# A change to a kernel

A Trainium2 kernel in raw Bass. Each change is traced through the code before it is run; then its result is given, and at the end why.

## The inputs

From the reference program:

~~~python
D_MODEL = 1024
BATCH = 1
SEQ = 256
DEPTH = 1
DEC_BATCH = 1
DEC_SEQ = 512
PAST_LEN = 128
HEAD_DIM = 64
N_Q_HEADS = 8
N_KV_HEADS = 2
GQA_GROUP = N_Q_HEADS // N_KV_HEADS
ATTN_WIDTH = N_Q_HEADS * HEAD_DIM
KV_WIDTH = N_KV_HEADS * HEAD_DIM
WINDOW = 128
BLOCK = 128
ROPE_DIM = HEAD_DIM // 4
ROPE_THETA = 500000.0
HYENA_WIDTH = D_MODEL // 2
HYENA_ORDER = 2
SHORT_CONV = 3
FILTER_EMB = 33
FILTER_HIDDEN = 64
N_DIRS = 2
FILTER_OUT = N_DIRS * HYENA_ORDER * HYENA_WIDTH
DECAY_PCT_SHORT = 0.3
DECAY_PCT_LONG = 1.5
DECAY_TARGET = 1e-2
DECAY_SHIFT = 0.05
D_FF = 4 * D_MODEL
NORM_EPS = 1e-6
Q_END = ATTN_WIDTH
K_END = Q_END + KV_WIDTH
V_END = K_END + KV_WIDTH
HY_END = V_END + (HYENA_ORDER + 1) * HYENA_WIDTH
IN_PROJ_WIDTH = HY_END + 2 * D_MODEL
NEG_INF = -1e30
kernel_name = 'hybrid_swa_hyena_adaln_encoder'
~~~

The reference program's inputs, by name, type and shape:

~~~text
x_prompt: float32 [1, 256, 1024]
x_sample: float32 [1, 512, 1024]
c_prompt: float32 [1, 1024]
c_sample: float32 [1, 1024]
w_ada: float32 [1, 1024, 6144]
b_ada: float32 [1, 6144]
norm1_g: float32 [1, 1024]
w_in: float32 [1, 1024, 4352]
attn_sink: float32 [1, 8]
conv_w: float32 [1, 3, 1536]
conv_b: float32 [1, 1536]
filt_w1: float32 [1, 33, 64]
filt_b1: float32 [1, 64]
filt_freq1: float32 [1, 64]
filt_w2: float32 [1, 64, 64]
filt_b2: float32 [1, 64]
filt_freq2: float32 [1, 64]
filt_w3: float32 [1, 64, 2048]
hyena_bias: float32 [1, 2, 512]
w_attn_o: float32 [1, 512, 1024]
w_hyena_o: float32 [1, 512, 1024]
w_out: float32 [1, 1024, 1024]
norm2_g: float32 [1, 1024]
w_up: float32 [1, 1024, 4096]
w_down: float32 [1, 4096, 1024]
w_ada_final: float32 [1024, 2048]
b_ada_final: float32 [2048]
final_g: float32 [1024]
~~~

## The kernel

This version passes the check below. Parts that the changes do not touch are left out, as marked.

~~~python
from contextlib import ExitStack
import concourse.bass as bass
from concourse import mybir
F32 = mybir.dt.float32
F32R = mybir.dt.float32r
ALU = mybir.AluOpType
ACT = mybir.ActivationFunctionType
P = 128
D = 1024
KD = D // P
TS, TP = 512, 256
T = TS + TP
NTB = T // P
GROUPS = ((0, TS), (TS, TP))
HD = 64
NJ = 4
QKV = 768
HY0 = QKV
HW = 512
GATE0 = HY0 + 3 * HW
DFF = 4 * D
NCH = DFF // D
EPS = 1e-6
PI = 3.141592653589793
TWO_PI_A = 6.28125
TWO_PI_B = 0.0019350051879882812
TWO_PI_C = 2 * PI - TWO_PI_A - TWO_PI_B
MAGIC = 12582912.0
T_Q, T_K, T_V, T_HY, T_GATE, T_MERGE, T_OUT, T_MLP = 0, 4, 5, 6, 18, 34, 42, 50
A_MERGE, A_OUT, A_MLP = 34, 50, 58
MOD_N = 64
MOD_A = 16
SH1, SC1, G1, SH2, SC2, G2, SHF, SCF = (8 * i for i in range(8))
V_C, V_N1, V_N2, V_NF, V_HB, V_BA, V_CB, V_N = 0, 16, 24, 32, 40, 48, 112, 124
UNITS = ((0, 0, 2), (0, 2, 2), (1, 0, 4))
STEPS = [(u, r) for r in range(2) for u in range(3)]
ATT = [(qb, kv) for qb in range(NTB) for kv in range(2)]
STAGES = {t: [] for t in range(T_MERGE)}
for _n in range(len(ATT)):
    STAGES[T_HY + 2 + _n].append(("values", _n))
for _n in range(len(ATT)):
    STAGES[T_HY + 1 + _n].append(("scores", _n))
for _n in range(len(STEPS)):
    STAGES[T_GATE + 1 + 2 * _n].insert(1 if _n == 0 else 0, ("turn", _n))
    STAGES[T_GATE + 2 + 2 * _n].append(("forward", _n))
    STAGES[T_GATE + 3 + 2 * _n].append(("inverse", _n))
MOD_BATCH = [(3 * b, min(3, MOD_A - 3 * b)) for b in range(6)]
for _t in range(T_GATE):
    MOD_BATCH.append((sum(MOD_BATCH[-1]), 2 if _t < T_HY else 3))
assert sum(MOD_BATCH[-1]) == MOD_N
MB_A = 6
MOD_ENDS = [m + n for m, n in MOD_BATCH[:MB_A]]
def att_keys(qb):
    lo, hi = (0, 4) if qb < 4 else (4, 6)
    first, last = max(qb - 1, lo), min(qb + 1, hi - 1)
    return first, last - first + 1, P * (first - qb + 1)
def program(nc, a, out_p, out_s):
    with ExitStack() as ctx:
        def sem(name):
            return ctx.enter_context(nc.semaphore(name))
        def region(*layouts, keep=None):
            got = []
            for layout in layouts[:-1]:
                with ExitStack() as e:
                    got.append([e.enter_context(nc.sbuf_tensor(*t)) for t in layout])
            got.append([ctx.enter_context(nc.sbuf_tensor(*t)) for t in layouts[-1]])
            return got
        def sb(name, shape, dt=F32):
            return ctx.enter_context(nc.sbuf_tensor(name, shape, dt))
        raw = [sb(f"w_raw{i}", [P, KD, P]) for i in range(2)]
        whi = [sb(f"w_hi{i}", [P, KD, P], F32R) for i in range(2)]
        wlo = [sb(f"w_lo{i}", [P, KD, P], F32R) for i in range(2)]
        (w3, w3eo, ftab, dec, taps), (act,) = region(
            [("filt_w3", [64, 2048], F32), ("filt_w3eo", [64, 2, 1024], F32), ("filt_tab", [P, 4, 2, 256], F32),
             ("filt_decay", [P, 4, 512], F32), ("filt_taps", [P, 2, 4, 512], F32)],
            [("act_hilo", [P, 2, KD, T], F32R)])
        ((zh, fa, fb, fk, h1, fout, sqA, accA, rstdA, tnA, hfA, vrow, vrow2),
         (cos, sin, rt, vtmp, S, PT, _, mask, rot),
         (gst, tabFp, tabIp, _, tabI, spec, tabF, cm), (hid,)) = region(
            [("filt_zh", [64, T], F32), ("filt_arg", [64, T], F32), ("filt_red", [64, T], F32),
             ("filt_turn", [64, T], F32), ("filt_h1", [64, T], F32), ("filt_out", [P, 2, 2, 512], F32),
             ("n0_sq", [P, T], F32), ("n0_acc", [P, T], F32), ("n0_rstd", [P, T], F32),
             ("n0_t", [P, 2, T], F32), ("n0_h", [P, 2, T], F32), ("vec_rows", [P, P], F32),
             ("conv_rows", [36, P], F32)],
            [("rope_cos", [P, T], F32), ("rope_sin", [P, T], F32), ("rope_rot", [P, T], F32),
             ("v_tmp", [P, T], F32), ("att_s", [P, 2, NJ, 384], F32), ("att_pT", [P, 2, 3, NJ * P], F32),
             ("r2_gap1", [P, 2560], F32), ("mask", [P, 384], F32), ("rope_perm", [P, P], F32)],
            [("gates_out", [P, 2, T], F32), ("dft_fwd_p", [P, 4, P], F32), ("dft_inv_p", [P, 4, P], F32),
             ("r2_gap2", [P, 512], F32), ("dft_inv", [P, 4, 2, 256], F32), ("hy_spec", [P, 2, 2, 4, 256], F32),
             ("dft_fwd", [P, 4, 2, 256], F32), ("hy_cross", [P, 1024], F32)],
            [("hidden_hilo", [P, 2, KD, T], F32R)])
        (mrawB, mhiB, mloB), (eo, eoT, Y, yeo, yfull), (xT,) = region(
            [("mod_rawB", [P, 2, KD, P], F32), ("mod_hiB", [P, 2, KD, P], F32R), ("mod_loB", [P, 2, KD, P], F32R)],
            [("hy_fold", [P, 1024], F32), ("hy_foldT", [P, 1024], F32), ("hy_prod", [P, 4, 2, 256], F32),
             ("hy_halves", [P, 1024], F32), ("hy_y", [P, 1024], F32)],
            [("xT", [P, KD, T], F32)])
        ((mrawA, mhiA, mloA, xnat, ftab_p, dec_p), (xv, qk, V), (_, gin),
         (tmp, sqB, accB, rstdB, tnB, hfB, onat)) = region(
            [("mod_rawA", [P, 2, KD, P], F32), ("mod_hiA", [P, 2, KD, P], F32R), ("mod_loA", [P, 2, KD, P], F32R),
             ("x_rows", [P, NTB, D], F32), ("filt_tab_p", [P, 4, P], F32), ("filt_decay_p", [P, 2, 512], F32)],
            [("hy_xv", [P, 12, T], F32), ("qk", [P, 5, T], F32), ("v_rows", [P, NTB, P], F32)],
            [("r4_gap", [P, 4 * T], F32), ("gates_in", [P, 2, 2, T], F32)],
            [("ev_tmp", [P, 3, T], F32), ("n_sq", [P, T], F32), ("n_acc", [P, T], F32), ("n_rstd", [P, T], F32),
             ("n_t", [P, 2, T], F32), ("n_h", [P, 2, T], F32), ("y_rows", [P, NTB, D], F32)])
        NB = [(sqA, accA, rstdA, tnA, hfA), (sqB, accB, rstdB, tnB, hfB), (sqB, accB, rstdB, tnB, hfB)]
        ident = sb("ident", [P, P])
        ones = sb("ones", [P, P])
        cst = sb("c_hilo", [P, KD, 66], F32R)
        sel = sb("mod_sel", [4, 2])
        mrow = sb("mod_rows", [4, 3 * P])
        vT = sb("vecT", [P, V_N])
        cwT = sb("conv_wT", [P, 36])
        csig = sb("c_sig", [P, 16])
        cact = sb("c_act", [P, 16])
        modT = sb("modT", [P, 64, 2])
        asc = sb("norm_scale", [P, 3, KD, 2])
        fE = sb("filt_even", [P, 512])
        fw1 = sb("filt_w1", [33, 64])
        fw2 = sb("filt_w2", [64, 64])
        fv = sb("filt_vec", [64, 4])
        sink = sb("sink", [P, 8])
        mx = sb("att_max", [P, 2, NJ])
        nmx = sb("att_negmax", [P, 2, NJ])
        sd = sb("att_sinkd", [P, 2, NJ])
        es = sb("att_sinke", [P, 2, NJ])
        den = sb("att_den", [P, 2, NJ])
        rden = sb("att_rden", [P, 2, NJ])
        epsc = sb("eps", [P, 1])
        acc_ps = ctx.enter_context(nc.psum_tensor("acc_ps", [P, 2, 1024], F32))
        wk = ctx.enter_context(nc.psum_tensor("wk", [P, 2048], F32))
        xT_d = nc.dram_tensor("xT_spill", [P, KD * T], F32).ap()
        gate_d = nc.dram_tensor("gate_spill", [P, 16 * T], F32).ap().rearrange("p (i n) -> p i n", n=T)
        spec_d = [nc.dram_tensor(f"spec{g}", [2, 2, P, (4, 2)[g] * 512], F32).ap() for g in range(2)]
        landed = [sem(f"w_landed{i}") for i in range(2)]
        hi_done, lo_done = sem("w_hi_done"), sem("w_lo_done")
        acc_ready = sem("acc_ready")
        acc_free = [sem(f"acc_free{i}") for i in range(2)]
        ld_vec, ld_z, ld_filt, ld_filt2, ld_rope, ld_tab, ld_x2 = (
            sem(n) for n in ("ld_vec", "ld_z", "ld_filt", "ld_filt2", "ld_rope", "ld_tab", "ld_xback"))
        ld_x = [sem(f"ld_x{i}") for i in range(NTB)]
        ld_mod = [sem(f"ld_mod{i}") for i in range(2)]
        ld_spec = [sem(f"ld_spec{i}") for i in range(2)]
        ld_gate = [sem(f"ld_gate{i}") for i in range(2)]
# ... lines 144 to 154 left out
        mod_used, mod_done, asc_done = sem("mod_used"), sem("mod_done"), sem("asc_done")
        n_sq, n_acc, n_ps, n_std, n_rstd, n_t, n_hf, n_hi, n_lo = (
            sem(n) for n in ("n_sq", "n_acc", "n_ps", "n_std", "n_rstd", "n_t", "n_hf", "n_hi", "n_lo"))
        cv_mid, cv_part = sem("cv_mid"), sem("cv_part")
        rot_ready, rope_step, rope_done = sem("rot_ready"), sem("rope_step"), sem("rope_done")
# ... lines 160 to 172 left out
        def uses_to(t):
            if not isinstance(t, int) or t >= T_OUT:
                return t + A_OUT - T_OUT + 1
            return t + 1 if t < T_MERGE else A_MERGE + 2 * (t - T_MERGE) + 2
        n_dma = [2 if T_Q <= t < T_K else 3 if T_MERGE <= t < T_OUT else 1 for t in range(T_MLP)]
        landed_at = [16 * sum(n_dma[t % 2:t + 1:2]) for t in range(T_MLP)]
# ... lines 179 to 188 left out
        for g in range(2):
            for r in range(2):
                FU += [(g, r, 0, e, mp) for e in range(2) for mp in range(2 - g)]
                tap_end[g, r] = len(FU)
                FU += [(g, r, 1, pq, kt) for pq in range(2) for kt in range(2 - g)]
                spec_end[g, r] = len(FU)
        bank_of, bank_reader = {}, []
        p_first = [sum(att_keys(q)[1] for q, _ in ATT[:n]) for n in range(len(ATT))]
        for t in range(T_MERGE):
            for kind, n in STAGES[t]:
                bank_of[kind, n] = len(bank_reader)
                if kind == "scores":
                    bank_reader += [(s_max, NJ * n + j + 1) for j in range(NJ)]
                elif kind == "values":
                    bank_reader += [(p_copied, p_first[n] + kb + 1) for kb in range(att_keys(ATT[n][0])[1])]
                    bank_reader += [(o_copied, n + 1)]
                elif kind == "turn":
                    bank_reader += [(turn_copied, 2 * n + e + 1) for e in range(2)]
                elif kind == "forward":
                    bank_reader += [(prod_done, 4 * n + b + 1) for b in range(4)]
                else:
                    bank_reader += [(inv_copied, 2 * n + e + 1) for e in range(2)]
        def bank(kind, n, i):
            return 512 * ((bank_of[kind, n] + i) % 3)
        def mod_bufs(mt):
            return (mrawA, mhiA, mloA) if mt < MOD_A else (mrawB, mhiB, mloB)
        block = ctx.enter_context(nc.Block())
        @block.sync
        def _(sp):
# ... lines 218 to 238 left out
            def mod_load(mt):
                if mt >= 2:
                    sp.wait_ge(m_hi, mt - 1)
                    sp.wait_ge(m_lo, mt - 1)
                src = w_ada[:, :, P * mt:P * mt + P] if mt < 48 else w_adaf[:, :, P * (mt - 48):P * (mt - 47)]
                sp.dma_start(mod_bufs(mt)[0][:, mt % 2], src).then_inc(ld_mod[mt % 2], 16)
# ... lines 245 to 258 left out
            for mt in range(MOD_A, MOD_A + 2):
                mod_load(mt)
            sp.wait_ge(n_lo, KD)
            sp.wait_ge(f_stored[0], 16 * 6)
            sp.wait_ge(f_stored[1], 16 * 6)
# ... lines 264 to 266 left out
            for t in range(2, T_MERGE + 2):
# ... lines 268 to 272 left out
                if t == 10:
                    sp.wait_ge(v_rows, 1)
                    for dst, name in ((tabF, "t_fwd_s"), (tabFp, "t_fwd_p"), (tabIp, "t_inv_p")):
                        sp.dma_start(dst[:], a[name]).then_inc(ld_tab, 16)
                if t >= 21 and t % 2:
                    n = (t - 21) // 2 + 1
                    if n == 1:
                        sp.wait_ge(o_copied, len(ATT))
                        sp.dma_start(tabI[:], a["t_inv_s"]).then_inc(ld_tab, 16)
                    for n in ((0, 1) if n == 1 else (n,)):
                        if n >= len(STEPS):
                            continue
                        u, rr = STEPS[n]
# ... lines 286 to 294 left out
            weights(T_MERGE + 3)
            sp.wait_ge(z_done, len(STEPS))
            sp.dma_start(xT[:].rearrange("p k n -> p (k n)"), xT_d).then_inc(ld_x2, 16)
            for t in range(T_MERGE + 4, T_MLP):
# ... lines 299 to 320 left out
        def _(pool):
# ... lines 322 to 333 left out
            e = 0
            for f, (g, r, kind, pq, kt) in enumerate(FU):
                if kind == 1:
                    pool.wait_ge(f_free, f + 1)
                    dst = spec_d[g][r, pq].rearrange("p (s k n) -> p s k n", s=2, n=512)[:, :, kt, :]
# ... lines 339 to 358 left out
            def unfold(n):
                u, r = STEPS[n]
                g, ct0, nct = UNITS[u]
                L = GROUPS[g][1]
                y4 = yeo[:].rearrange("p (c e n) -> p c e n", e=2, n=L // 2)
                full = yfull[:].rearrange("p (c n) -> p c n", n=L)
                pool.wait_ge(inv_copied, 2 * n + 2)
                if n >= 1:
                    pool.wait_ge(z_done, n)
                pool.tensor_tensor(full[:, :, 0:L // 2], y4[:, :, 0, :], y4[:, :, 1, :], ALU.add)
                pool.tensor_tensor(full[:, :, ::-1][:, :, 0:L // 2], y4[:, :, 0, :], y4[:, :, 1, :],
                                   ALU.subtract).then_inc(y_done, 1)
            fold(0)
            for n in range(len(STEPS)):
                if n + 1 < len(STEPS):
                    fold(n + 1)
                unfold(n)
        @block.tensor
        def _(pe):
            def gemm_k(slot, s, k, kw, src, first, last):
                for i, (w, x) in enumerate(((whi[s], 0), (whi[s], 1), (wlo[s], 0))):
                    for c0, L in GROUPS:
                        mm = pe.matmul(acc_ps[:, slot, c0:c0 + L], w[:, kw, :], src[:, x, k, c0:c0 + L],
                                       start=(first and i == 0), stop=(last and i == 2))
                return mm
            def gemm(t, src, parts=None, k_waits=()):
                s = t % 2
                pe.wait_ge(hi_done, t + 1)
                pe.wait_ge(lo_done, t + 1)
                parts = parts or [(t, range(KD))]
                for a_i, ks in parts:
                    if a_i >= 2:
                        pe.wait_ge(acc_free[a_i % 2], a_i // 2)
                    for k in ks:
                        for sm, base in k_waits:
                            pe.wait_ge(sm, base + k)
                        mm = gemm_k(a_i % 2, s, k, k, src, k == ks[0], k == ks[-1])
                    if ks[-1] != KD - 1:
                        mm.then_inc(acc_ready, 1)
                mm.then_inc(acc_ready, 1)
            def mod_tile(b, i):
                mt = MOD_BATCH[b][0] + i
                _, mhi, mlo = mod_bufs(mt)
                pe.wait_ge(m_hi, mt + 1)
                pe.wait_ge(m_lo, mt + 1)
                if i == 0 and b >= 1:
                    pe.wait_ge(mod_done, b)
                o = wk[0:66, 1536 + P * i:1536 + P * i + P]
                for k in range(KD):
                    pe.matmul(o, cst[:, k, :], mhi[:, mt % 2, k, :], start=(k == 0), stop=False)
                    mm = pe.matmul(o, cst[:, k, :], mlo[:, mt % 2, k, :], start=False, stop=(k == KD - 1))
                mm.then_inc(mod_used, 1)
            def mod_sum(b):
                pe.wait_ge(m_row, b + 1)
                for i in range(MOD_BATCH[b][1]):
                    mm = pe.matmul(wk[:, 1920 + 2 * i:1920 + 2 * i + 2], mrow[:, P * i:P * i + P], sel[:],
                                   start=True, stop=True)
                mm.then_inc(m_sum, 1)
            def norm_sum(q):
                pe.wait_ge(n_acc, KD * q + KD)
                for c0, L in GROUPS:
                    mm = pe.matmul(wk[:, c0:c0 + L], ones[:], NB[q][1][:, c0:c0 + L], start=True, stop=True)
                mm.then_inc(n_ps, 1)
# ... lines 422 to 424 left out
            def filt_mlp(layer):
                for c0, L in GROUPS:
                    if layer == 0:
                        mm = pe.matmul(acc_ps[0:64, 0, c0:c0 + L], fw1[:], zh[0:33, c0:c0 + L], start=True, stop=True)
                    else:
                        mm = pe.matmul(acc_ps[0:64, 1, c0:c0 + L], fw2[:], h1[:, c0:c0 + L], start=True, stop=True)
                mm.then_inc(fm_ready, 1)
            def turn_x(u):
                b, h = u // 2, u % 2
                pe.wait_ge(ld_x[b], 16)
                if u >= 2:
                    pe.wait_ge(xt_copied, u - 1)
                for k in range(4):
                    mm = pe.transpose(wk[:, 512 * (u % 2) + P * k:512 * (u % 2) + P * k + P],
                                      xnat[:, b, P * (4 * h + k):P * (4 * h + k) + P], ident[:])
                mm.then_inc(xt_ready, 1)
# ... lines 441 to 451 left out
            pe.wait_ge(ld_filt2, 16 * 5)
            for f, (g, r, kind, p, q) in enumerate(FU):
                c0, L = GROUPS[g]
                n_e = 2 - g
                if f >= 2:
                    pe.wait_ge(f_free, f - 1)
                if kind == 0:
                    for j in range(2):
                        m = 2 * q + j
# ... lines 461 to 482 left out
            norm_sum(0)
            pe.wait_ge(f_free, len(FU))
            def rope_turn(j):
                pe.wait_ge(acc_free[(T_Q + j) % 2], (T_Q + j) // 2 + 1)
                if j >= 1:
                    pe.wait_ge(rope_step, j)
                for c0, L in GROUPS:
                    mm = pe.matmul(wk[:, c0:c0 + L], rot[:], qk[:, j, c0:c0 + L], start=True, stop=True)
                mm.then_inc(rot_ready, 1)
            def turn_v():
                pe.wait_ge(acc_free[T_V % 2], T_V // 2 + 1)
                pe.wait_ge(rope_step, 5)
                for b in range(NTB):
                    mm = pe.transpose(wk[:, P * b:P * b + P], vtmp[:, P * b:P * b + P], ident[:])
                mm.then_inc(v_turned, 1)
            def take(kind, n, i):
                b = bank_of[kind, n] + i
                if b >= 3:
                    pe.wait_ge(*bank_reader[b - 3])
                return 512 * (b % 3)
            def scores(n):
                qb, kv = ATT[n]
                first, nk, _ = att_keys(qb)
                h = slice(HD * kv, HD * kv + HD)
                for j in range(NJ):
                    c = take("scores", n, j)
                    pe.matmul(wk[:, c:c + P * nk], qk[h, j, P * qb:P * qb + P], qk[h, 4, P * first:P * (first + nk)],
                              start=True, stop=True).then_inc(s_ready, 1)
            def values(n):
                qb, kv = ATT[n]
                first, nk, _ = att_keys(qb)
                pe.wait_ge(s_norm, n + 1)
                done = p_first[n]
                for kb in range(nk):
                    c = take("values", n, kb)
                    for j in range(NJ):
                        mm = pe.transpose(wk[:, c + P * j:c + P * j + P], S[:, n % 2, j, P * kb:P * kb + P], ident[:])
                    mm.then_inc(p_ready, 1)
                c = take("values", n, nk)
                for kb in range(nk):
                    pe.wait_ge(p_copied, done + kb + 1)
                    mm = pe.matmul(wk[:, c:c + 512], V[:, first + kb, :], PT[:, n % 2, kb, :],
                                   start=(kb == 0), stop=(kb == nk - 1))
                mm.then_inc(o_ready, 1)
            def turn(n):
                g, _, nct = UNITS[STEPS[n][0]]
                h = GROUPS[g][1] // 2
                e4 = eo[:].rearrange("p (c e n) -> p c e n", e=2, n=h)
                pe.wait_ge(fold_done, n + 1)
                for e in range(2):
                    c = take("turn", n, e)
                    for j in range(h // P):
                        for ct in range(nct):
                            mm = pe.transpose(wk[:, c + j * 256 + P * ct:c + j * 256 + P * ct + P],
                                              e4[:, ct, e, P * j:P * j + P], ident[:])
                    mm.then_inc(turn_ready, 1)
            def forward(n):
                g, _, nct = UNITS[STEPS[n][0]]
                pe.wait_ge(turn_copied, 2 * n + 2)
                if n == 0:
                    pe.wait_ge(ld_tab, 16 * 4)
                for b in range(4):
                    c = take("forward", n, b)
                    ks, x = b // 2, b % 2
                    for d in range(2):
                        e = ks ^ d
                        o = wk[:, c + 256 * d:c + 256 * d + 256]
                        if g == 0:
                            for j in range(2):
                                mm = pe.matmul(o, tabF[:, 2 * ks + d, j, P * x:P * x + P],
                                               eoT[:, 512 * e + 256 * j:512 * e + 256 * j + 256],
                                               start=(j == 0), stop=(j == 1))
                        else:
                            mm = pe.matmul(o, tabFp[:, 2 * ks + d, :], eoT[:, 512 * e + 256 * x:512 * e + 256 * x + 256],
                                           start=True, stop=True)
                    mm.then_inc(fwd_ready, 1)
            def inverse(n):
                g, _, nct = UNITS[STEPS[n][0]]
                pe.wait_ge(prod_done, 4 * n + 4)
                for ct in range(nct):
                    per = nct // 2
                    if ct % per == 0:
                        c = take("inverse", n, ct // per)
                    for part in range(2):
                        if g == 0:
                            o = wk[:, c + 256 * part:c + 256 * part + 256]
                            terms = [(Y[:, 2 * ks + kt, ks ^ part, P * ct:P * ct + P], tabI[:, 2 * ks + (ks ^ part), kt, :])
                                     for ks in range(2) for kt in range(2)]
                        else:
                            o = wk[:, c + 256 * (ct % 2) + P * part:c + 256 * (ct % 2) + P * part + P]
                            terms = [(Y[:, 2 * ks + ct // 2, ks ^ part, P * (ct % 2):P * (ct % 2) + P],
                                      tabIp[:, 2 * ks + (ks ^ part), :]) for ks in range(2)]
                        for i, (w, x) in enumerate(terms):
                            mm = pe.matmul(o, w, x, start=(i == 0), stop=(i == len(terms) - 1))
                    if ct % per == per - 1:
                        mm.then_inc(inv_ready, 1)
            run = {"scores": scores, "values": values, "turn": turn, "forward": forward, "inverse": inverse}
            for t in range(T_MERGE):
                b = MB_A + t
                if 0 < t <= T_GATE:
                    mod_sum(b - 1)
                gemm(t, act, k_waits=((n_hi, 1), (n_lo, 1)) if t == 0 else ())
                if 1 <= t <= T_V:
                    rope_turn(t - 1)
                if t == T_HY:
                    turn_v()
                    pe.wait_ge(v_rows, 1)
                for i in range(2 if t < T_GATE else 0):
                    mod_tile(b, i)
                for kind, n in STAGES[t]:
                    run[kind](n)
                if t < T_GATE and MOD_BATCH[b][1] == 3:
                    mod_tile(b, 2)
            for m in range(KD):
                gemm(T_MERGE + m, act, parts=[(A_MERGE + 2 * m, range(4)), (A_MERGE + 2 * m + 1, range(4, 8))],
                     k_waits=((sp_hi, 1), (sp_lo, 1)) if m == 0 else ())
            for m in range(KD):
                gemm(T_OUT + m, hid, parts=[(A_OUT + m, range(KD))],
                     k_waits=((mg_hi, 1), (mg_lo, 1)) if m == 0 else ())
            norm_sum(1)
            with pe.Fori(0, NCH) as c:
                with pe.Fori(0, KD // 2) as i:
                    for s in range(2):
                        pe.wait_ge(hi_done, T_MLP + 1 + c * 16 + i * 2 + s)
                        pe.wait_ge(lo_done, T_MLP + 1 + c * 16 + i * 2 + s)
                        pe.wait_ge(acc_free[s], A_MLP // 2 + c * 8 + i)
                        for k in range(KD):
                            if s == 0:
                                pe.wait_ge(n_hi, KD + k + 1)
                                pe.wait_ge(n_lo, KD + k + 1)
                            mm = gemm_k(s, s, k, k, act, k == 0, k == KD - 1)
                        mm.then_inc(acc_ready, 1)
                with pe.Fori(0, KD // 2) as i:
                    for s in range(2):
                        pe.wait_ge(hi_done, T_MLP + KD + 1 + c * 16 + i * 2 + s)
                        pe.wait_ge(lo_done, T_MLP + KD + 1 + c * 16 + i * 2 + s)
                        pe.wait_ge(acc_free[s], A_MLP // 2 + KD // 2 + c * 8 + i)
                        for k in range(KD):
                            if s == 0 and k in (0, KD - 2, KD - 1):
                                need = KD - 2 if k == 0 else k + 1
                                pe.wait_ge(hid_hi, need + c * 8)
                                pe.wait_ge(hid_lo, need + c * 8)
                            mm = gemm_k(s, s, k, k, hid, k == 0, k == KD - 1)
                        mm.then_inc(acc_ready, 1)
            norm_sum(2)
            for s in range(2):
                pe.wait_ge(acc_free[s], A_MLP // 2 + 32)
            for k in range(KD):
                pe.wait_ge(n_hf, 32 + 2 * k + 2)
                if k >= 2:
                    pe.wait_ge(y_copied, k - 1)
                for b in range(NTB):
                    mm = pe.transpose(acc_ps[:, k % 2, P * b:P * b + P], hfB[:, k % 2, P * b:P * b + P], ident[:])
                mm.then_inc(y_turned, 1)
        @block.scalar
        def _(act_e):
            r0 = 0
            for src, n in ((a["c_sample"], 8), (a["c_prompt"], 8), (a["norm1_g"], 8), (a["norm2_g"], 8)):
                act_e.dma_start(vrow[r0:r0 + n, :], src.rearrange("o (k p) -> (o k) p", p=P)).then_inc(ld_vec, 16)
                r0 += n
            act_e.dma_start(vrow[V_NF:V_HB, :], a["final_g"].rearrange("(k p) -> k p", p=P)).then_inc(ld_vec, 16)
            act_e.dma_start(vrow[V_HB:V_BA, :], a["hyena_bias"][0].rearrange("o (k p) -> (o k) p", p=P)).then_inc(ld_vec, 16)
            act_e.dma_start(vrow[V_BA:V_BA + 48, :], a["b_ada"].rearrange("o (k p) -> (o k) p", p=P)).then_inc(ld_vec, 16)
            act_e.dma_start(vrow[V_BA + 48:V_CB, :], a["b_ada_final"].rearrange("(k p) -> k p", p=P)).then_inc(ld_vec, 16)
            act_e.dma_start(vrow[V_CB:V_N, :], a["conv_b"].rearrange("o (k p) -> (o k) p", p=P)).then_inc(ld_vec, 16)
            act_e.dma_start(vrow2[:], a["conv_w"][0].rearrange("i (k p) -> (i k) p", p=P)).then_inc(ld_vec, 16)
            act_e.dma_start(ident[:], a["t_ident"]).then_inc(ld_vec, 16)
            act_e.dma_start(sink[:], a["attn_sink"].partition_broadcast(P)).then_inc(ld_vec, 16)
            def split_mod(mt):
                raw_m, mhi, _ = mod_bufs(mt)
                act_e.wait_ge(ld_mod[mt % 2], 16 * (mt // 2 + 1))
                if mt >= 2:
                    act_e.wait_ge(mod_used, mt - 1)
                act_e.activation(mhi[:, mt % 2], raw_m[:, mt % 2], ACT.Copy).then_inc(m_hi, 1)
            def split_w(t, s=None, count=None):
                s = t % 2 if s is None else s
                act_e.wait_ge(landed[s], landed_at[t] if count is None else count)
                if count is not None or t >= 2:
                    act_e.wait_ge(acc_ready, uses_to(t - 2))
                act_e.activation(whi[s][:], raw[s][:], ACT.Copy).then_inc(hi_done, 1)
            def square(q, k):
                sq, _, _, tn, _ = NB[q]
                if k >= 2:
                    act_e.wait_ge(n_acc, KD * q + k - 1)
                dst = sq[:] if k % 2 == 0 else tn[:, 1]
                act_e.activation(dst, xT[:, k, :], ACT.Square).then_inc(n_sq, 1)
            def norm_std(q):
                act_e.wait_ge(n_ps, q + 1)
                act_e.activation(NB[q][2][:], wk[:, 0:T], ACT.Sqrt, bias=epsc[:, 0:1], scale=1.0 / D).then_inc(n_std, 1)
            def norm_apply(q, k):
                tn, hf = NB[q][3], NB[q][4]
                act_e.wait_ge(n_t, KD * q + k + 1)
                if k >= 2:
                    if q < 2:
                        act_e.wait_ge(n_lo, KD * q + k - 1)
                    else:
                        act_e.wait_ge(y_turned, k - 1)
                sh = (SH1, SH2, SHF)[q]
                for g, (c0, L) in enumerate(GROUPS):
                    act_e.activation(hf[:, k % 2, c0:c0 + L], tn[:, k % 2, c0:c0 + L], ACT.Identity,
                                     bias=modT[:, sh + k, g:g + 1], scale=asc[:, q, k, g:g + 1]).then_inc(n_hf, 1)
                if q < 2:
                    act_e.wait_ge(n_hf, 16 * q + 2 * k + 2)
                    act_e.activation(act[:, 0, k, :], hf[:, k % 2, :], ACT.Copy).then_inc(n_hi, 1)
            act_e.wait_ge(vt_copied, 2)
            act_e.activation(csig[:], vT[:, V_C:V_C + 16], ACT.Sigmoid).then_inc(csig_done, 1)
# ... lines 689 to 691 left out
            def xt_copy(u):
                b, h = u // 2, u % 2
                act_e.wait_ge(xt_ready, u + 1)
                act_e.activation(xT[:, 4 * h:4 * h + 4, P * b:P * b + P],
                                 wk[:, 512 * (u % 2):512 * (u % 2) + 512].rearrange("p (k n) -> p k n", k=4),
                                 ACT.Copy).then_inc(xt_copied, 1)
# ... lines 698 to 701 left out
            for u in range(6, 12):
                xt_copy(u)
            act_e.wait_ge(f_arg, 2)
            act_e.activation(zh[:], fb[:], ACT.Sin).then_inc(f_sin, 1)
            act_e.wait_ge(xt_copied, 12)
            for k in range(KD):
                square(0, k)
            last_spec = 0
            split_mod(0)
            split_mod(1)
            for f, (g, r, kind, pq, kt) in enumerate(FU):
                if kind == 1:
                    act_e.wait_ge(f_ready, f + 1)
                    if last_spec:
                        act_e.wait_ge(f_free, last_spec)
                    act_e.activation(fE[:], acc_ps[:, f % 2, 0:512], ACT.Copy).then_inc(f_even, 1)
                    last_spec = f + 1
                if 2 <= f < MOD_A:
                    split_mod(f)
                if f in (7, 9):
                    split_w((f - 7) // 2)
            norm_std(0)
            act_e.wait_ge(asc_done, 2)
            act_e.wait_ge(f_ready, len(FU))
            for k in range(KD):
                norm_apply(0, k)
            def expo(n):
                b = n % 2
                nk = att_keys(ATT[n][0])[1]
                act_e.wait_ge(s_sd, n + 1)
                act_e.activation(es[:, b], sd[:, b], ACT.Exp).then_inc(s_es, 1)
                for j in range(NJ):
                    act_e.activation(S[:, b, j, 0:P * nk], S[:, b, j, 0:P * nk], ACT.Exp, bias=nmx[:, b, j:j + 1],
                                     accum_out=den[:, b, j:j + 1]).then_inc(s_exp, 1)
            def values_out(n):
                qb, kv = ATT[n]
                nk = att_keys(qb)[1]
                for kb in range(nk):
                    c = bank("values", n, kb)
                    act_e.wait_ge(p_ready, p_first[n] + kb + 1)
                    act_e.activation(PT[:, n % 2, kb, :], wk[:, c:c + 512], ACT.Copy).then_inc(p_copied, 1)
                h = slice(HD * kv, HD * kv + HD)
                act_e.wait_ge(o_ready, n + 1)
                c = bank("values", n, nk)
                act_e.activation(qk[h, 0:NJ, P * qb:P * qb + P], wk[h, c:c + 512].rearrange("p (j n) -> p j n", j=NJ),
                                 ACT.Copy).then_inc(o_copied, 1)
            def turn_out(n):
                for e in range(2):
                    c = bank("turn", n, e)
                    act_e.wait_ge(turn_ready, 2 * n + e + 1)
                    if n >= 1:
                        act_e.wait_ge(fwd_ready, 4 * n)
                    act_e.activation(eoT[:, 512 * e:512 * e + 512], wk[:, c:c + 512], ACT.Copy).then_inc(turn_copied, 1)
            def inverse_out(n):
                for h in range(2):
                    c = bank("inverse", n, h)
                    act_e.wait_ge(inv_ready, 2 * n + h + 1)
                    if n >= 1:
                        act_e.wait_ge(y_done, n)
                    act_e.activation(yeo[:, 512 * h:512 * h + 512], wk[:, c:c + 512], ACT.Copy).then_inc(inv_copied, 1)
            run = {"scores": expo, "values": values_out, "turn": turn_out, "inverse": inverse_out,
                   "forward": lambda n: None}
            for i in range(2):
                split_mod(MOD_A + i)
            for t in range(T_MERGE):
                s = t % 2
                act_e.wait_ge(acc_ready, t + 1)
                src = acc_ps[:, s, 0:T]
                if t < T_V:
                    act_e.activation(qk[:, t, :], src, ACT.Copy).then_inc(acc_free[s], 1)
                elif t == T_V:
                    act_e.activation(vtmp[:], src, ACT.Copy).then_inc(acc_free[s], 1)
                elif t < T_GATE:
                    m = t - T_HY
                    act_e.activation(xv[:, m, :], src, ACT.Identity, bias=vT[:, V_CB + m:V_CB + m + 1],
                                     scale=cwT[:, 12 + m:13 + m]).then_inc(cv_mid, 1)
                else:
                    i = t - T_GATE
                    if i >= 2:
                        act_e.wait_ge(gate_stored[i % 2], 16 * (i // 2))
                    act_e.activation(gst[:, i % 2, :], src, ACT.Sigmoid).then_inc(acc_free[s], 1)
                if t == T_HY:
                    act_e.wait_ge(v_turned, 1)
                    act_e.activation(V[:].rearrange("p b n -> p (b n)"), wk[:, 0:T], ACT.Copy).then_inc(v_rows, 1)
                split_w(t + 2)
                if t >= T_GATE:
                    i = t - T_GATE
                    act_e.wait_ge(acc_free[s], t // 2 + 1)
                    act_e.dma_start(gate_d[:, i, :], gst[:, i % 2, :]).then_inc(gate_stored[i % 2], 16)
                b = MB_A + t
                if t < T_GATE and MOD_BATCH[b][1] == 3:
                    split_mod(MOD_BATCH[b][0] + 2)
                for kind, n in STAGES[t]:
                    run[kind](n)
                if t < T_GATE - 1:
                    for i in range(2):
                        split_mod(MOD_BATCH[b + 1][0] + i)
            act_e.wait_ge(z_done, len(STEPS))
            act_e.wait_ge(o_copied, len(ATT))
            act_e.wait_ge(acc_ready, T_MERGE)
            for i in range(2):
                act_e.wait_ge(gate_stored[i], 16 * KD)
            def gates_back(m):
                for x in range(2):
                    act_e.dma_start(gin[:, m % 2, x, :], gate_d[:, KD * x + m, :]).then_inc(ld_gate[m % 2], 16)
            gates_back(0)
            gates_back(1)
            for k in range(KD):
                src = qk[:, k, :] if k < 4 else xv[:, 4 + k, :]
                act_e.activation(act[:, 0, k, :], src, ACT.Copy).then_inc(sp_hi, 1)
            for m in range(KD):
                act_e.wait_ge(mg_done, m + 1)
                act_e.activation(hid[:, 0, m, :], tmp[:, 2, :] if m % 2 else sqB[:], ACT.Copy).then_inc(mg_hi, 1)
                if m + 2 < KD:
                    gates_back(m + 2)
                split_w(T_MERGE + m + 2)
            for m in range(KD):
                act_e.wait_ge(acc_free[m % 2], A_OUT // 2 + m // 2 + 1)
                square(1, m)
                if m < KD - 2:
                    split_w(T_OUT + m + 2)
                else:
                    s = m % 2
                    split_w(T_OUT + m + 2, s, 16 * (landed_base[s] + 1))
            norm_std(1)
            act_e.wait_ge(asc_done, 4)
            for k in range(KD):
                norm_apply(1, k)
            def up(c):
                with act_e.Fori(0, KD // 2) as i:
                    for s in range(2):
                        u = c * 8 + i * 2 + s
                        act_e.wait_ge(acc_ready, A_MLP + 1 + c * 16 + i * 2 + s)
                        act_e.activation(tmp[:, s, :], acc_ps[:, s, 0:T], ACT.Relu)\
                            .then_inc(acc_free[s], 1)
                        split_w(T_MLP + 2 + c * 16 + i * 2 + s, s, (landed_base[s] + 2 + c * 8 + i) * 16)
                        act_e.wait_ge(up_sq, u + 1)
                        act_e.activation(hid[:, 0, bass.ds(i * 2 + s, 1), :].rearrange("p o n -> p (o n)"),
                                         hfB[:, s, :], ACT.Copy).then_inc(hid_hi, 1)
            with act_e.Fori(0, NCH - 1) as c:
                up(c)
                with act_e.Fori(0, KD // 2) as i:
                    for s in range(2):
                        split_w(T_MLP + KD + 2 + c * 16 + i * 2 + s, s, (landed_base[s] + 6 + c * 8 + i) * 16)
            up(NCH - 1)
            for m in range(KD):
                if m < KD - 2:
                    t = T_MLP + 16 * (NCH - 1) + KD + m + 2
                    split_w(t, m % 2, 16 * (landed_base[m % 2] + (t - T_MLP) // 2 + 1))
                act_e.wait_ge(acc_free[m % 2], A_OUT // 2 + 1 + KD * NCH + m // 2)
                square(2, m)
            norm_std(2)
            act_e.wait_ge(asc_done, 6)
            for k in range(KD):
                norm_apply(2, k)
        @block.vector
        def _(dve):
            def split_w(t, s=None, count=None):
                s = t % 2 if s is None else s
                dve.wait_ge(landed[s], landed_at[t] if count is None else count)
                dve.wait_ge(hi_done, t + 1)
                dve.tensor_tensor(wlo[s][:], raw[s][:], whi[s][:], ALU.subtract).then_inc(lo_done, 1)
            def norm_acc(q, k):
                sq, acc, _, tn, _ = NB[q]
                dve.wait_ge(n_sq, KD * q + k + 1)
                if k == 0:
                    dve.tensor_copy(acc[:], sq[:]).then_inc(n_acc, 1)
                else:
                    dve.wait_ge(n_acc, KD * q + k)
                    dve.tensor_tensor(acc[:], acc[:], sq[:] if k % 2 == 0 else tn[:, 1], ALU.add).then_inc(n_acc, 1)
            def norm_rstd(q):
                rstd = NB[q][2]
                dve.wait_ge(n_std, q + 1)
                dve.reciprocal(rstd[:], rstd[:]).then_inc(n_rstd, 1)
                dve.wait_ge(n_rstd, q + 1)
            def norm_scale(q):
                for g in range(2):
                    v = (V_N1, V_N2, V_NF)[q]
                    sc = (SC1, SC2, SCF)[q]
                    dve.scalar_tensor_tensor(asc[:, q, :, g], modT[:, sc:sc + KD, g], 1.0, vT[:, v:v + KD],
                                             ALU.add, ALU.mult).then_inc(asc_done, 1)
            def norm_t(q, k):
                if k >= 2:
                    dve.wait_ge(n_hf, 16 * q + 2 * k - 2)
                dve.tensor_tensor(NB[q][3][:, k % 2], xT[:, k, :], NB[q][2][:], ALU.mult).then_inc(n_t, 1)
            def norm_lo(q, k):
                dve.wait_ge(n_hi, KD * q + k + 1)
                dve.tensor_tensor(act[:, 1, k, :], NB[q][4][:, k % 2], act[:, 0, k, :], ALU.subtract).then_inc(n_lo, 1)
            def norm_apply(q):
                for k in range(KD + 1):
                    if k < KD:
                        norm_t(q, k)
                    if k >= 1:
                        norm_lo(q, k - 1)
            def split_mod(mt):
                raw_m, mhi, mlo = mod_bufs(mt)
                dve.wait_ge(ld_mod[mt % 2], 16 * (mt // 2 + 1))
                dve.wait_ge(m_hi, mt + 1)
                dve.tensor_tensor(mlo[:, mt % 2], raw_m[:, mt % 2], mhi[:, mt % 2], ALU.subtract).then_inc(m_lo, 1)
            def mod_rows(b):
                mt, n = MOD_BATCH[b]
                dve.wait_ge(mod_used, mt + n)
                if b >= 1:
                    dve.wait_ge(m_sum, b)
                dve.tensor_copy(mrow[:, 0:P * n], wk[0:4, 1536:1536 + P * n]).then_inc(m_row, 1)
            def mod_out(b):
                mt, n = MOD_BATCH[b]
                dve.wait_ge(m_sum, b + 1)
                for g in range(2):
                    last = dve.tensor_tensor(
                        modT[:, mt:mt + n, g], wk[:, 1920:1920 + 2 * n].rearrange("p (j g) -> p j g", g=2)[:, :, g],
                        vT[:, V_BA + mt:V_BA + mt + n], ALU.add)
                last.then_inc(mod_done, 1)
            def chain(ins):
                steps[0] += 1
                ins.then_inc(f_step, 1)
                dve.wait_ge(f_step, steps[0])
# ... lines 919 to 949 left out
            e = 0
            for f, (g, r, kind, p, q) in enumerate(FU):
                mt = f - 2
                if mt in MOD_ENDS:
                    mod_rows(MOD_ENDS.index(mt))
                dve.wait_ge(f_ready, f + 1)
                if kind == 0:
                    prev = [spec_end[x] for x in ((0, 0), (0, 1), (1, 0), (1, 1)) if spec_end[x] <= f]
                    if prev:
# ... lines 959 to 982 left out
            def conv_sides(t):
                s, m = t % 2, t - T_HY
                dve.wait_ge(cv_mid, m + 1)
                for c0, L in GROUPS:
                    dve.scalar_tensor_tensor(xv[:, m, c0 + 1:c0 + L], acc_ps[:, s, c0:c0 + L - 1], cwT[:, m:m + 1],
                                             xv[:, m, c0 + 1:c0 + L], ALU.mult, ALU.add).then_inc(cv_part, 1)
                for g, (c0, L) in enumerate(GROUPS):
                    dve.wait_ge(cv_part, 2 * m + 1 + g)
                    last = dve.scalar_tensor_tensor(xv[:, m, c0:c0 + L - 1], acc_ps[:, s, c0 + 1:c0 + L],
                                                    cwT[:, 24 + m:25 + m], xv[:, m, c0:c0 + L - 1], ALU.mult, ALU.add)
                last.then_inc(acc_free[s], 1)
            def rope(j):
                dve.wait_ge(rot_ready, j + 1)
                if j >= 1:
                    dve.wait_ge(rope_done, j)
                dve.tensor_tensor(rt[:], wk[:, 0:T], sin[:], ALU.mult).then_inc(rope_step, 1)
                dve.tensor_tensor(qk[:, j, :], qk[:, j, :], cos[:], ALU.mult).then_inc(rope_mul, 1)
                dve.wait_ge(rope_step, j + 1)
                dve.wait_ge(rope_mul, j + 1)
                dve.tensor_tensor(qk[:, j, :], qk[:, j, :], rt[:], ALU.add).then_inc(rope_done, 1)
# ... lines 1003 to 1017 left out
            def softmax_out(n):
                b = n % 2
                nk = att_keys(ATT[n][0])[1]
                dve.wait_ge(s_exp, NJ * n + NJ)
                dve.wait_ge(s_es, n + 1)
                dve.tensor_tensor(den[:, b], den[:, b], es[:, b], ALU.add).then_inc(s_den, 1)
                dve.wait_ge(s_den, n + 1)
                dve.reciprocal(rden[:, b], den[:, b]).then_inc(s_rden, 1)
                dve.wait_ge(s_rden, n + 1)
                for j in range(NJ):
                    last = dve.tensor_scalar(S[:, b, j, 0:P * nk], S[:, b, j, 0:P * nk], rden[:, b, j:j + 1], None, ALU.mult)
                last.then_inc(s_norm, 1)
# ... lines 1030 to 1060 left out
            def attend(n):
                softmax_in(n)
                softmax_out(n)
            run = {"scores": attend, "values": lambda n: None, "turn": lambda n: None, "forward": products,
                   "inverse": combine}
            for i in range(2):
                split_mod(MOD_A + i)
            for t in range(T_MERGE):
# ... lines 1069 to 1078 left out
                if t == T_GATE:
                    dve.wait_ge(mod_done, len(MOD_BATCH))
                    norm_scale(1)
                    norm_scale(2)
                if t < T_GATE and MOD_BATCH[b][1] == 3:
                    split_mod(MOD_BATCH[b][0] + 2)
                for kind, n in STAGES[t]:
                    run[kind](n)
                if t < T_GATE:
                    mod_rows(b)
# ... lines 1089 to 1091 left out
            for k in range(KD):
                src = qk[:, k, :] if k < 4 else xv[:, 4 + k, :]
                dve.wait_ge(sp_hi, k + 1)
                dve.tensor_tensor(act[:, 1, k, :], src, act[:, 0, k, :], ALU.subtract).then_inc(sp_lo, 1)
            for m in range(KD):
                if m >= 1:
# ... lines 1098 to 1110 left out
            def residual(s, m, gate, before):
                if before is not None:
                    dve.wait_ge(acc_free[s], before)
                for g, (c0, L) in enumerate(GROUPS):
                    row = xT[:, bass.ds(m, 1), c0:c0 + L].rearrange("p o n -> p (o n)")
                    last = dve.scalar_tensor_tensor(
                        row, acc_ps[:, s, c0:c0 + L], modT[:, bass.ds(gate + m, 1), g:g + 1].rearrange("p o n -> p (o n)"),
                        row, ALU.mult, ALU.add)
                last.then_inc(acc_free[s], 1)
# ... lines 1120 to 1132 left out
            def up(c):
                with dve.Fori(0, KD // 2) as i:
                    for s in range(2):
                        u = c * 8 + i * 2 + s
                        dve.wait_ge(acc_free[s], A_MLP // 2 + 1 + c * 8 + i)
                        dve.tensor_tensor(hfB[:, s, :], tmp[:, s, :], tmp[:, s, :], ALU.mult).then_inc(up_sq, 1)
                        split_w(T_MLP + 2 + c * 16 + i * 2 + s, s, (landed_base[s] + 2 + c * 8 + i) * 16)
                        dve.wait_ge(hid_hi, u + 1)
                        m = bass.ds(i * 2 + s, 1)
                        dve.tensor_tensor(hid[:, 1, m, :].rearrange("p o n -> p (o n)"), hfB[:, s, :],
                                          hid[:, 0, m, :].rearrange("p o n -> p (o n)"), ALU.subtract).then_inc(hid_lo, 1)
                        dve.wait_ge(hid_lo, u + 1)
# ... lines 1145 to 1169 left out
def tables():
# ... lines 1171 to 1200 left out
    def rows(m):
        return m.reshape(-1, P, m.shape[1]).transpose(1, 0, 2)
    for L, n in ((TS, "s"), (TP, "p")):
        half = L // 2
# ... lines 1205 to 1224 left out
        if n == "p":
            for q in ("t_filt_p", "t_fwd_p", "t_inv_p"):
                out[q] = out[q][:, :, 0, :]
    return {k: np.ascontiguousarray(v.astype(f)) for k, v in out.items()}
_INS = ["x_prompt", "x_sample", "c_prompt", "c_sample", "w_ada", "b_ada", "norm1_g", "w_in", "attn_sink", "conv_w",
        "conv_b", "filt_w1", "filt_b1", "filt_freq1", "filt_w2", "filt_b2", "filt_freq2", "filt_w3", "hyena_bias",
        "w_attn_o", "w_hyena_o", "w_out", "norm2_g", "w_up", "w_down", "w_ada_final", "b_ada_final", "final_g"]
def kernel(**inputs):
# ... lines 1233 to 1239 left out
    for n, v in host.items():
        arrays["in_" + n] = v
        a[n] = nc.dram_tensor("in_" + n, v.shape, mybir.dt.from_np(v.dtype), kind="ExternalInput").ap()
    out_p = nc.dram_tensor("out_p", (1, TP, D), F32, kind="ExternalOutput").ap()
    out_s = nc.dram_tensor("out_s", (1, TS, D), F32, kind="ExternalOutput").ap()
    program(nc, a, out_p, out_s)
    r = run_bass_kernel_spmd(nc, [arrays], core_ids=[0])
    return r.results[0]["out_p"], r.results[0]["out_s"]
~~~

## The check

Each version is built for the chip and then run in the instruction-level simulator with its race detector on. The run must end, and the outputs must be finite and agree with the reference within bounds. A version can fail by a data race, a semaphore race, a deadlock, NaN or inf, wrong values, a read of memory that it has not written, or a refusal by the build. The simulator fills memory that was never written with NaN and refuses most reads of bytes that still belong to an earlier tile. The race detector takes semaphore waits and drains, with what follows from them, as order. Queue order serves between TensorE's matmuls and transposes, except in the row-tile case below; on another engine it does not order a compute instruction's write after an earlier compute instruction's read, whatever the distance. It also counts as data races, when nothing orders them, two engines on one PSUM bank and 32-partition quadrant, reads included; two matmuls from different row tiles of one tiling mode into one bank and quadrant; and two Pool instructions in which different Q7 cores both read or both write the same 16 partitions, the cores being counted from each operand's start partition. A wait on an engine's compute instruction covers its earlier compute instructions. Most reads of SBUF or PSUM bytes last written under another tensor's name are refused, padding included.

## Change 1, to the kernel above

~~~diff
--- before.py
+++ after.py
@@ -579,17 +579,20 @@
             run = {"scores": scores, "values": values, "turn": turn, "forward": forward, "inverse": inverse}
             for t in range(T_MERGE):
                 b = MB_A + t
+                gemm(t, act, k_waits=((n_hi, 1), (n_lo, 1)) if t == 0 else ())
                 if 0 < t <= T_GATE:
                     mod_sum(b - 1)
-                gemm(t, act, k_waits=((n_hi, 1), (n_lo, 1)) if t == 0 else ())
                 if 1 <= t <= T_V:
                     rope_turn(t - 1)
                 if t == T_HY:
                     turn_v()
                     pe.wait_ge(v_rows, 1)
+                first = STAGES[t][:1] if STAGES[t] and STAGES[t][0][0] == "values" else []
+                for kind, n in first:
+                    run[kind](n)
                 for i in range(2 if t < T_GATE else 0):
                     mod_tile(b, i)
-                for kind, n in STAGES[t]:
+                for kind, n in STAGES[t][len(first):]:
                     run[kind](n)
                 if t < T_GATE and MOD_BATCH[b][1] == 3:
                     mod_tile(b, 2)
~~~

### Trace

1. Inventory.
 - Hunk A, first part: in the PE loop over `range(T_MERGE)`, `mod_sum(b - 1)` moves from before `gemm(t, ...)` to after it. Touched: `wk` columns 1920 on (bank 3 of `wk`), `mrow`, `m_row`, `m_sum`; `gemm` touches `acc_ps`, `hi_done`, `lo_done`, `acc_free`, `acc_ready`.
 - Hunk A, second part: `first` takes the leading stage when it is "values" and runs it before `mod_tile(b, 0)` and `mod_tile(b, 1)`. Touched: rotating `wk` banks 0 to 2, `S`, `PT`, `V`, `p_ready`, `p_copied`, `o_ready`, `s_norm`; `mod_tile` touches bank 3, `m_hi`, `m_lo`, `mod_done`, `mod_used`.
 - Remaining stages run from `STAGES[t][len(first):]`, so no stage is dropped or repeated.

2. Move of `mod_sum`: could `gemm(t)` now wait on something that needs `m_sum`? `gemm(t)` waits for `hi_done` and `lo_done` at t+1, and for `acc_free[t % 2]` at t//2 when t >= 2. The splits of tile t and the release of tile t-2 belong to loop trip t-2 on ACT and DVE as far as printed. `mod_sum(b - 1)` at trip t serves `mod_out(b - 1)`. The call site of `mod_out` lies in left-out DVE lines (1069 to 1078 or 1089 to 1091). If it sits at the end of trip t-1 or the start of trip t, trip t-2 of DVE is already behind it, so `gemm(t)` does not need it. No cycle shows in the printed lines.

3. Does the moved `mod_sum` meet another engine in bank 3? It still follows `pe.wait_ge(m_row, b + 1)` with b its own argument, and `m_row` comes from the DVE copy out of `wk[0:4, 1536:...]`, so that read has finished. `gemm` writes only `acc_ps`. The next `mod_tile(b, 0)` still waits for `mod_done >= b`, the finish of the DVE read at 1920. Nothing changes there.

4. When does `first` hold something? `len(ATT)` is 12. Values n is in `STAGES[8 + n]`, appended before scores n+1, so for t = 8 to 19 the first entry is values. At t = 19 the first turn is inserted at index 1, behind values 11. For t = 6 and below the list is empty; at t = 7 the lead is scores 0, so `first` is empty. At t = 18 and 19 no `mod_tile` runs, so the order is as before. The real change covers t = 8 to 17. Bank allocation in `bank_of` follows stage order, which is preserved.

5. Values 0 at t = 8: its first wait is `s_norm >= 1`. DVE runs `attend(0)` in trip 7, ahead of `mod_rows(13)`, so this does not depend on trip 8's mod tiles. Its transposes then raise `p_ready`. `att_keys(0)` gives first 0 and nk = 2, so two transposed banks. PE next meets `pe.wait_ge(p_copied, done + kb + 1)`, that is `p_copied >= 1`.

6. Who raises `p_copied`? Only `values_out(0)` on ACT, run in ACT's trip 8. ACT's order in that trip: wait `acc_ready >= 9`; convolution activation for m = 2; `split_w(10)`; then
`if t < T_GATE and MOD_BATCH[b][1] == 3: split_mod(MOD_BATCH[b][0] + 2)`; and only then `for kind, n in STAGES[t]: run[kind](n)`.
Does that `split_mod` need a PE instruction that now sits behind values 0?

7. Numbers. The first six batches cover tiles 0 to 15. Trips 0 to 5 take two each: tiles 16 to 27. Trip 6 has (28, 3), trip 7 (31, 3), trip 8 (34, 3) with b = 14. ACT therefore calls `split_mod(36)`, which executes `act_e.wait_ge(mod_used, mt - 1)`, i.e. `mod_used >= 35`. Each `mod_tile` adds one to `mod_used`. At the end of PE trip 7, including `mod_tile(13, 2)`, tiles 0 to 33 are done: the value is 34. The 35th increment is `mod_tile(14, 0)`, tile 34, whose buffer half 0 tile 36 reuses.

8. In the changed PE stream `mod_tile(14, 0)` comes after values 0. PE stands at `p_copied >= 1`; ACT stands at `mod_used >= 35` ahead of `values_out(0)`. No other instruction increments either semaphore in between. PE, in its instruction stream, cannot pass a wait, and the Trainium skill gives ScalarE as strict FIFO; its reorder window on PE only pulls weight loads ahead. The two engines wait on each other for ever. Previously tiles 34 and 35 were issued before values 0, so `mod_used` reached 36 without `p_copied`.

9. Remaining places. Operands and shapes are unaltered, and no new name is read. Trips 9 to 17 would repeat the same cycle, with `split_mod(39)` needing 38 at t = 9, but are never reached. Scores 0 at t = 7 still runs after two mod tiles, and PE's scores do not wait on `p_copied` there except by bank reuse, which counts `s_max`.

10. Weighing: the `mod_sum` move closes on the printed waits. The early values stage forms a certain PE/ACT cycle at t = 8, independent of timing, and no race was found ahead of it. The forecast is a deadlock.

Verdict before the run: it deadlocks (chance of passing: 2 in 100).

### Result

The version deadlocked.

~~~text
DeadlockException: Deadlock detected!
simulate(): machine quiescent with 36 timeline(s) still parked — deadlock:
  core 0 I-2002: parked on SemWait { wait: SyncWait { sync_type: semaphore, id: 194, ant_name: Some("p_copied"), wait_mode: sem_ge_imm, wait_value: Some(1), wait_reg: None }, receive_overhead_ns: 29 }
  core 0 I-214: parked on SemWait { wait: SyncWait { sync_type: semaphore, id: 133, ant_name: Some("mod_hi"), wait_mode: sem_ge_imm, wait_value: Some(37), wait_reg: None }, receive_overhead_ns: 0 }
  core 0 I-576: parked on SemWait { wait: SyncWait { sync_type: semaphore, id: 105, ant_name: Some("acc_free0"), wait_mode: sem_ge_imm, wait_value: Some(9), wait_reg: None }, receive_overhead_ns: 8 }
  core 0 I-5976: parked on SemWait { wait: SyncWait { sync_type: semaphore, id: 154, ant_name: Some("mod_used"), wait_mode: sem_ge_imm, wait_value: Some(35), wait_reg: None }, receive_overhead_ns: 8 }
[cut]
~~~

## Trying a fix

Steps 5 to 8 found this: `p_copied` 1 is PE's wait in values 0, `mod_used` 35 ACT's in `split_mod(36)`; `mod_hi` 37 is that split's missing increment. The message is cut. ACT must run a leading values stage before its third split, as PE now does.

~~~diff
--- before.py
+++ after.py
@@ -793,7 +793,10 @@
                     act_e.dma_start(gate_d[:, i, :], gst[:, i % 2, :]).then_inc(gate_stored[i % 2], 16)
                 b = MB_A + t
+                first = STAGES[t][:1] if STAGES[t] and STAGES[t][0][0] == "values" else []
+                for kind, n in first:
+                    run[kind](n)
                 if t < T_GATE and MOD_BATCH[b][1] == 3:
                     split_mod(MOD_BATCH[b][0] + 2)
-                for kind, n in STAGES[t]:
+                for kind, n in STAGES[t][len(first):]:
                     run[kind](n)
                 if t < T_GATE - 1:
~~~

`values_out(0)` now supplies `p_copied` before `split_mod(36)`, so PE finishes values 0 and issues tile 34. Scores stay behind the split on ACT, since DVE's `attend` follows its own split, which needs `m_hi`. Values on DVE does nothing, so its order stands. Trips 9 to 17 close alike, and buffer waits are unchanged. The remaining risk is a hidden dependence in left-out lines, chiefly around `mod_out` and `softmax_in`; it looks small. Chance of passing: 92 in 100.

The patched version passed the check.

The run confirms the stage order on ACT together with both PE moves; neither PE move was tested alone, and the patched version was not run on a chip. It cures the fault and keeps the whole change. It gives up the third split's place ahead of the values copies. "ACT must run" is too strong: issuing `mod_tile(b, 0)` before values on PE would also free ACT, at the cost of part of the change.

## Why change 1 failed

The rule is the code's own waits with in-order issue on each engine: no wait may need an increment that stands behind the work waiting for it. In the first kernel the same ACT wait stood ahead of the values copies, but PE issued the first two mod tiles of the trip before values. A chip would hang too; the Trainium skill's page "Debugging Trainium Hangs" lists unsatisfiable semaphore waits as a cause.

The trace in hindsight. The trace's forecast was right, by the true cause: steps 6 to 8 decided it and hold. Step 5 is slightly false where it says "PE next meets" `p_copied`. Before that comes `take("values", n, nk)`, bank index 4 + 2 = 6, which waits on `bank_reader[3]`, `s_max` >= 4; it does not hold PE, as the message shows.

Step 2 rested on the unprinted call of `mod_out`. The patched version keeps the moved `mod_sum`, so the simulator accepts that order. Step 9's repeat at later trips, `split_mod(39)` needing 38, recounts correctly; the failing version never reached it, and the patched version passes through those trips with ACT's order mended.

To carry over. When work is moved earlier on one engine past instructions that feed a second engine, read the second engine's stream up to the increment the moved work awaits, and check that no wait there needs an instruction now placed behind it.
